# A change to a kernel

A Trainium2 kernel in Tile. Each change is traced through the code before it is run; then its result is given, and at the end why.

## The inputs

From the reference program:

~~~python
D_MODEL = 2048
BATCH = 1
SEQ = 256
DEPTH = 1
MEM_LEN = 256
RMS_EPS = 1e-6
A_HEADS = 12
A_HEAD_DIM = 128
A_WIDTH = A_HEADS * A_HEAD_DIM
MOBA_BLOCK = 256
MOBA_TOPK = 3
MOBA_Q_CHUNK = 32
REL_BUCKETS = 32
REL_MAX_DIST = 128
B_HEAD_DIM = 64
B_WIDTH = 1536
B_HEADS = B_WIDTH // B_HEAD_DIM
DECAY_LORA = max(32, int(round(1.8 * math.sqrt(D_MODEL) / 32)) * 32)
AAA_LORA = DECAY_LORA
LNX_EPS = 64e-5
C_HEADS = 4
C_HEAD_DIM = 256
C_WIDTH = C_HEADS * C_HEAD_DIM
N_BRANCHES = 3
IN_SPLITS = (3 * A_WIDTH, A_WIDTH, 3 * B_WIDTH, B_WIDTH, DECAY_LORA, AAA_LORA, C_WIDTH, C_WIDTH, N_BRANCHES * D_MODEL)
IN_WIDTH = sum(IN_SPLITS)
kernel_name = 'hybrid_moba_rwkv7_mem_block'
_first_inputs = setup_inputs
_narrow_inputs = setup_inputs
~~~

The reference program's inputs, by name, type and shape:

~~~text
x: float32 [1, 256, 2048]
mem: float32 [1, 256, 2048]
rel_bias: float32 [32, 12]
norm_g: float32 [1, 2048]
mem_norm_g: float32 [1, 2048]
w_in: float32 [1, 2048, 20672]
rw_mu_r: float32 [1, 1536]
rw_mu_k: float32 [1, 1536]
rw_mu_v: float32 [1, 1536]
rw_mu_w: float32 [1, 96]
rw_mu_a: float32 [1, 96]
rw_w0: float32 [1, 1536]
rw_w_decay2: float32 [1, 96, 1536]
rw_a0: float32 [1, 1536]
rw_w_aaa2: float32 [1, 96, 1536]
rw_k_k: float32 [1, 1536]
rw_k_a: float32 [1, 1536]
rw_r_k: float32 [1, 24, 64]
rw_lnx_w: float32 [1, 1536]
rw_lnx_b: float32 [1, 1536]
w_mem_kv: float32 [1, 2048, 2048]
w_proj_a: float32 [1, 1536, 2048]
w_proj_b: float32 [1, 1536, 2048]
w_proj_c: float32 [1, 1024, 2048]
w_out: float32 [1, 2048, 2048]
final_norm_g: float32 [2048]
~~~

## The kernel

This version passes the check below. Parts that the changes do not touch are left out, as marked.

~~~python
import math
from collections import deque
from contextlib import ExitStack
import numpy as np
import concourse.bass as bass
import concourse.tile as tile
from concourse import mybir
from concourse._compat import with_exitstack
FT = mybir.dt.float32
FR = mybir.dt.float32r
AF = mybir.ActivationFunctionType
OP = mybir.AluOpType
AX = mybir.AxisListType
T = 256
D = 2048
HA = 12
BW = 1536
NG = 6
KC = 4
CW = 256
NEG = -1.0e30
DECAY = -math.exp(-0.5)
def bucket_onehot():
    dist = 255 - np.arange(256)
    nf = np.maximum(dist, 16).astype(np.float32)
    large = 16 + (np.log(nf / np.float32(16)) / np.float32(math.log(8.0)) * np.float32(16)).astype(np.int32)
    b = np.where(dist < 16, dist, np.minimum(large, 31))
    return (np.arange(32)[:, None] == b[None, :]).astype(np.float32)
@with_exitstack
def tile_hybrid(ctx: ExitStack, tc: tile.TileContext, x, mem, rel_bias, norm_g, mem_norm_g, w_in,
# ... lines 31 to 34 left out
    const = ctx.enter_context(tc.tile_pool(name="const", bufs=1))
    big = ctx.enter_context(tc.tile_pool(name="big", bufs=1))
    wp = ctx.enter_context(tc.tile_pool(name="wp", bufs=1))
    stat = ctx.enter_context(tc.tile_pool(name="stat", bufs=2))
    psum = ctx.enter_context(tc.tile_pool(name="psum", bufs=1, space=bass.MemoryType.PSUM))
    dram = ctx.enter_context(tc.tile_pool(name="dram", bufs=1, space=bass.MemoryType.DRAM))
    ctx.enter_context(tc.manual_schedule())
    def ps_main():
        return psum.tile([128, 512], FT, name="pm", bufs=2)
    def ps_side():
        return psum.tile([128, 512], FT, name="psd", bufs=6)
    hT = big.tile([128, 16, 2, 256], FR, name="hT")
    ya = big.tile([128, 12, 256], FT, name="ya")
    yb = big.tile([128, 12, 256], FT, name="yb")
    p0 = ExitStack()
    xp = p0.enter_context(tc.tile_pool(name="xp", bufs=1))
    x_sb = xp.tile([128, 2, D], FT, name="x_sb")
    xv = x[0].rearrange("(t p) d -> p t d", p=128)
    for h in range(2):
        for t in range(2):
            cs = slice(h * D // 2, (h + 1) * D // 2)
            (nc.scalar if t else nc.sync).dma_start(x_sb[:, t, cs], xv[:, t, cs])
    ident = const.tile([128, 128], FT, name="ident")
    pool.memset(ident, 1.0)
    pool.affine_select(ident, ident, pattern=[[1, 128]], compare_op=OP.is_equal, fill=0.0,
                       base=0, channel_multiplier=-1)
    def flat(ap):
        n = 1
        for s in ap.shape:
            n *= s
        return bass.AP(tensor=ap.tensor, offset=ap.offset, ap=[[128, n // 128], [1, 128]])
    PC = {}
    def load_params(which, tag, eng):
        prow = xp.tile([128, 128], FT, name="prow" + tag)
        pool.memset(prow, 0.0)
        r0 = 0
        for nm, ap, n in which:
            if n:
                eng.dma_start(prow[r0:r0 + n, :], flat(ap))
            else:
                eng.dma_start(prow[r0:r0 + 1, 0:96], ap)
                n = 1
            PC[nm] = (tag, r0)
            r0 += n
        return prow
    par = {}
    def turn_params(prow, tag):
        p = ps_side()
        pe.transpose(p[:, 0:128], prow, ident)
        par[tag] = const.tile([128, 128], FT, name="par" + tag)
        dve.tensor_copy(par[tag], p[:, 0:128])
    def pcol(nm, i, n=128):
        tag, c = PC[nm]
        return par[tag][0:n, c + i:c + i + 1]
    prow1 = load_params((("g", norm_g, 16), ("mg", mem_norm_g, 16)), "1", nc.scalar)
    def rsqrt_a(ss, n, scale, eps, tag):
        v = stat.tile([128, n], FT, name="rs_v" + tag)
        dve.tensor_scalar(v, ss, scale, eps, op0=OP.mult, op1=OP.add)
        s = stat.tile([128, n], FT, name="rs_s" + tag)
        act.activation(s, v, AF.Sqrt)
        return v, s
    def rsqrt_b(v, s, n, tag):
        r = stat.tile([128, n], FT, name="rs_r" + tag)
        dve.reciprocal(r, s)
        dve.tensor_tensor(r, v, r, OP.mult)
        dve.tensor_tensor(s, s, r, OP.add)
        dve.tensor_scalar(s, s, 0.5, None, op0=OP.mult)
        dve.reciprocal(r, s)
        return r
    def norm_T(src, g_nm, dst, scr_pool, mid=None):
        ss = stat.tile([128, 2], FT, name="nt_ss")
        sp = stat.tile([128, 2, 2], FT, name="nt_sp")
        H = D // 2
        for h in range(2):
            for t in range(2):
                scr = scr_pool.tile([128, H], FT, name=f"nt_scr{t}")
                q = src[:, t, h * H:(h + 1) * H]
                if t:
                    dve.scalar_tensor_tensor(scr, q, 1.0, q, op0=OP.mult, op1=OP.mult, accum_out=sp[:, t, h:h + 1])
                else:
                    act.activation(scr, q, AF.Square, accum_out=sp[:, t, h:h + 1])
            if not mid:
                yield 1
        dve.tensor_reduce(ss, sp, AX.X, OP.add)
        v, s = rsqrt_a(ss, 2, 1.0 / D, 1e-6, "n")
        rstd = rsqrt_b(v, s, 2, "n")
        for h in range(2):
            cs = slice(h * H, (h + 1) * H)
            act.activation(src[:, 0, cs], src[:, 0, cs], AF.Copy, scale=rstd[:, 0:1])
            dve.tensor_scalar(src[:, 1, cs], src[:, 1, cs], rstd[:, 1:2], None, op0=OP.mult)
        if mid:
            mid()
        yield 1
        for k in range(0, 16, 4):
            ps = []
            for b in range(2):
                p = ps_side()
                pv = p.rearrange("p (a t c) -> p a t c", a=2, t=2)
                for a in range(2):
                    for t in range(2):
                        f = k + 2 * b + a
                        pe.transpose(pv[:, a, t], src[:, t, f * 128:(f + 1) * 128], ident)
                ps.append(p)
            for i in range(4):
                g = pcol(g_nm, k + i)
                q = ps[i // 2][:, (i % 2) * 256:(i % 2) * 256 + 256]
                act.activation(dst[:, k + i, 0], q, AF.Copy, scale=g)
                dve.scalar_tensor_tensor(dst[:, k + i, 1], q, g, dst[:, k + i, 0].bitcast(FT),
                                         op0=OP.mult, op1=OP.subtract)
            yield 1
    def split(dst, src):
        act.activation(dst[:, :, 0], src, AF.Copy)
        dve.tensor_tensor(dst[:, :, 1], src, dst[:, :, 0].bitcast(FT), OP.subtract)
    flags = {}
    lanes = []
    clock = [0]
    def add_lane(gen, rest=0):
        lanes.append([clock[0] + rest, gen])
    def later(rest, fn, *a):
        def g():
            fn(*a)
            yield 1
        add_lane(g(), rest)
    def step_lanes():
        clock[0] += 1
        for ln in list(lanes):
            if ln[0] > clock[0]:
                continue
            try:
                d = next(ln[1])
                ln[0] = clock[0] + (d or 1)
            except StopIteration:
                lanes.remove(ln)
    def force(*keys):
        n = 0
        while not all(k in flags for k in keys):
            step_lanes()
            n += 1
            assert n < 3000, (keys, "stuck")
        if n:
            print("forced", n, keys)
    def drain():
        n = 0
        while lanes:
            step_lanes()
            n += 1
            assert n < 3000, "stuck"
        if n:
            print("drained", n)
    def wait(*keys):
        while not all(k in flags for k in keys):
            yield 1
    class Job:
        def __init__(self, w, c0, n, kt, a, evac, mode="fm", m=128, before=None, pre=None):
            self.w, self.c0, self.n, self.kt, self.a = w, c0, n, kt, a
            self.evac, self.mode, self.m, self.before, self.pre = evac, mode, m, before, pre
    RAWA, SPA = 3, 2
    seq = []
    at = {"dma": 0, "split": 0}
    raws, wts = {}, {}
    def issue_dma():
        i = at["dma"]
        j, c = seq[i]
        r = wp.tile([128, KC, CW], FT, name="raw", bufs=RAWA)
        W = j.w.shape[-1]
        nc.sync.dma_start(r[:, :, 0:j.n], bass.AP(tensor=j.w.tensor, offset=j.w.offset + c * KC * 128 * W + j.c0,
                                                  ap=[[W, 128], [128 * W, KC], [1, j.n]]))
        raws[i] = r
        at["dma"] += 1
    def issue_split():
        i = at["split"]
        j, c = seq[i]
        w = wp.tile([128, KC, 2, CW], FR, name="wt", bufs=SPA + 1)
        r = raws.pop(i)
        act.activation(w[:, :, 0, 0:j.n], r[:, :, 0:j.n], AF.Copy)
        dve.tensor_tensor(w[:, :, 1, 0:j.n], r[:, :, 0:j.n], w[:, :, 0, 0:j.n].bitcast(FT), OP.subtract)
        wts[i] = w
        at["split"] += 1
    def prefetch(i):
        while True:
            if at["dma"] < len(seq) and at["dma"] - at["split"] < RAWA:
                issue_dma()
            elif at["split"] < min(at["dma"], i + SPA + 1):
                issue_split()
            else:
                break
    def issue_mm(i):
        j, c = seq[i]
        if c == 0:
            if j.before:
                j.before()
            j.ps = ps_main()
        if j.pre:
            j.pre(c)
        nch = j.kt // KC
        w = wts.pop(i)
        a = j.a() if callable(j.a) else j.a
        for f in range(2):
            o = j.ps[0:j.m, f * 256:(f + 1) * 256]
            for k in range(KC):
                kt = c * KC + k
                first = c == 0 and k == 0
                last = c == nch - 1 and k == KC - 1
                if j.mode == "fm":
                    wh = w[:, k, 0, f * j.m:(f + 1) * j.m]
                    wl = w[:, k, 1, f * j.m:(f + 1) * j.m]
                    ops = ((wh, a[:, kt, 0]), (wh, a[:, kt, 1]), (wl, a[:, kt, 0]))
                else:
                    ah = a[:, kt, 0, f * 128:(f + 1) * 128]
                    al = a[:, kt, 1, f * 128:(f + 1) * 128]
# ... lines 245 to 251 left out
    def two(p):
        return p.rearrange("p (a t) -> p a t", a=2)
    w_in2, wm2 = w_in[0], w_mem_kv[0]
    QA, KA, VA, ZA = 0, 1536, 3072, 4608
    RB, KB, VB, ZB = 6144, 7680, 9216, 10752
    LW, QC, ZC, GT = 12288, 12480, 13504, 14528
    E = {}
    p1 = ExitStack()
    def open_p1():
        nm = [0]
        rw = p1.enter_context(tc.tile_pool(name="rw", bufs=1))
        E["rw"] = rw
        for k, sh in (("GS", [128, 8, 4, 128]), ("XF", [128, 8, 128]), ("X64", [64, 8, 64]),
                      ("Z16", [128, 8, 32])):
            E[k] = rw.tile(sh, FT, name=k)
        pool.memset(E["GS"][64:128, :, :, 0:64], 0.0)
        for k in ("XF", "X64", "Z16"):
            pool.memset(E[k], 0.0)
        for k, n in (("lw", 97), ("la", 96)):
            E[k] = rw.tile([n, 256], FT, name=k + "_t")
    msk = const.tile([128, 2, 128], FT, name="msk")
    tri = const.tile([128, 130], FT, name="tri")
    ind = const.tile([128, 2], FT, name="ind")
    row16 = const.tile([128, 1], FT, name="row16")
    fd = dram.tile([HA, 128, 385], FT, name="fd")
    def consts_lane():
# ... lines 278 to 280 left out
        rb = xp.tile([32, HA], FT, name="rb")
        oh = xp.tile([32, 256], FT, name="oh")
# ... lines 283 to 296 left out
        fb = xp.tile([HA, 1, 385], FT, name="fb")
# ... lines 298 to 308 left out
    def shift_lerp(dst, ps, mu, done, m=128):
        rw = E["rw"]
        n = len(mu)
        raw = rw.tile([128, 2, 257], FT, name="lraw")
        pool.memset(raw[0:m, 0:n, 0:1], 0.0)
        act.activation(raw[0:m, 0:n, 1:257], ps, AF.Copy)
        d = rw.tile([128, 2, 256], FT, name="ld")
        pool.tensor_tensor(d[0:m, 0:n], raw[0:m, 0:n, 0:256], raw[0:m, 0:n, 1:257], OP.subtract)
        def fin():
            for i in range(n):
                dve.scalar_tensor_tensor(dst[i], d[0:m, i], mu[i], raw[0:m, i, 1:257], op0=OP.mult, op1=OP.add)
            done()
        later(2, fin)
    def lora_evac(ps):
        p0.close()
        open_p1()
        pool.memset(E["lw"][96:97, :], 1.0)
        def done():
            act.activation(E["lw"][0:96], E["lw"][0:96], AF.Tanh)
            flags["lora"] = True
        shift_lerp([E["lw"][0:96], E["la"]], two(ps)[0:96], [pcol("muw", 0, 96), pcol("mua", 0, 96)], done, m=96)
    St = {}
    def rkv_evac(g, nm, mu):
        def f(ps):
            if g:
                force(("rkv_free", g - 1))
            t = E["rw"].tile([128, 2, 256], FT, name=nm)
            St[nm, g] = t
            def done():
                flags[nm, g] = True
            shift_lerp([t[:, 0], t[:, 1]], two(ps), [pcol(mu, 2 * g), pcol(mu, 2 * g + 1)], done)
        return f
    def silu_evac(g, nm, free):
        def f(ps):
            if g:
                force((free, g - 1))
            z = E["rw"].tile([128, 2, 256], FT, name=nm)
            act.activation(z, two(ps), AF.Sigmoid)
            St[nm, g] = z
            def fin():
                dve.tensor_tensor(z, two(ps), z, OP.mult)
                flags[nm, g] = True
            later(1, fin)
        return f
    def keep_evac(nm, g):
        def f(ps):
            if g:
                force(("attn", g - 1))
            t = E["rw"].tile([128, 2, 256], FT, name=nm)
            act.activation(t, two(ps), AF.Copy)
            St[nm, g] = t
            flags[nm, g] = True
        return f
    def pairs_lane(g):
        rw = E["rw"]
        c0 = g * 256
        yield from wait("lora")
        if g:
            yield from wait(("decay_free", g - 1))
        wd = rw.tile([97, 256], FT, name="wd")
        wa = rw.tile([96, 256], FT, name="wa")
# ... lines 370 to 376 left out
        sg = rw.tile([128, 2, 256], FT, name="sg")
        act.activation(sg, two(p), AF.Tanh, scale=0.5)
        yield 1
        dve.tensor_scalar(sg, sg, 0.5, 0.5, op0=OP.mult, op1=OP.add)
        p = ps_side()
        av = rw.tile([128, 2, 256], FT, name="av")
        for q in range(2):
            pe.matmul(p[:, q * 256:(q + 1) * 256], wa[:, q * 128:(q + 1) * 128], E["la"], start=True, stop=True)
        for q in range(2):
            act.activation(av[:, q], p[:, q * 256:(q + 1) * 256], AF.Tanh, scale=0.5,
                           bias=pcol("a0", 2 * g + q))
        yield 1
        dve.tensor_scalar(av, av, 0.5, 0.5, op0=OP.mult, op1=OP.add)
        ep = rw.tile([128, 2, 2, 130], FT, name="ep")
        en = rw.tile([128, 2, 2, 130], FT, name="en")
# ... lines 392 to 398 left out
        yield 1
        yield from wait(("R", g), ("K", g))
        r, k = St.pop(("R", g)), St.pop(("K", g))
        kk = rw.tile([128, 2, 256], FT, name="kk")
        km = rw.tile([128, 2, 256], FT, name="km")
# ... lines 404 to 408 left out
        sq = rw.tile([128, 2, 256], FT, name="sg")
        act.activation(sq, kk, AF.Square)
        AR = rw.tile([128, 2, 2, 2, 128], FT, name="AR", bufs=2)
        tok = rw.tile([128, 2, 4, 128], FT, name="tok", bufs=2)
        nb = rw.tile([128, 2, 2, 2], FT, name="nb", bufs=2)
        bs = rw.tile([128, 2, 2, 2], FT, name="bs", bufs=2)
        esc = rw.tile([128, 2], FT, name="esc", bufs=2)
        def c2(t):
            return t.rearrange("p q (c j) -> p q c j", c=2)
# ... lines 418 to 423 left out
        if g:
            yield from wait(("gram", g - 1))
        yield 1
        Bf = rw.tile([128, 2, 2, 128], FT, name="Bf")
        Kf = rw.tile([128, 2, 2, 128], FT, name="Kf")
# ... lines 429 to 441 left out
        yield 1
        yield from wait(("V", g))
        v = St.pop(("V", g))
        for q in range(2):
# ... lines 446 to 458 left out
    def rw_lane(g, AR, Bf, Kf, tok, nb, bs, esc):
        rw, GS, XF, X64, Z16 = (E[k] for k in ("rw", "GS", "XF", "X64", "Z16"))
        if g:
            yield from wait(("state_free", g - 1))
        units = [(c * 4 + q * 2 + h, c, q, h) for c in range(2) for q in range(2) for h in range(2)]
        for u, c, q, h in units:
# ... lines 465 to 474 left out
            if h:
                yield 1
        flags["gram", g] = True
        d1 = dram.tile([4, 8, 32, 32], FT, name="d1", bufs=2)
        d2 = dram.tile([4, 8, 32, 32], FT, name="d2", bufs=2)
        for d in range(4):
            s = slice(32 * d, 32 * d + 32)
            nc.sync.dma_start(d1[d].rearrange("u s t -> s u t"), GS[s, :, 0, s])
        NB = rw.tile([32, 32, 32], FT, name="NB")
        X = rw.tile([32, 32, 32], FT, name="X")
        tmp = rw.tile([32, 2, 64], FT, name="fs_t")
# ... lines 486 to 490 left out
        def sub(t, off, *dims):
            return bass.AP(tensor=t.tensor, offset=t.offset + off, ap=[t.ap[0], [528, 2], *dims])
        for j in range(15):
            m, n = 15 - j, j + 1
            tv = tmp[:, :, 0:m * n].rearrange("p e (i c) -> p e i c", i=m)
            dve.tensor_tensor(tv, sub(NB, 32 * j + j + 1, [1, m], [0, n]), sub(X, 32 * j, [0, m], [1, n]), OP.mult)
            xs = sub(X, 32 * (j + 1), [32, m], [1, n])
            dve.tensor_tensor(xs, xs, tv, OP.add)
            if j in (4, 9):
                yield 1
        nc.sync.dma_start(d2.rearrange("d u i c -> (d u) i c"), X)
        yield 1
        XN = rw.tile([128, 8, 32], FT, name="XN")
        XT = rw.tile([128, 8, 32], FT, name="XT")
        D4 = [slice(32 * d, 32 * d + 32) for d in range(4)]
        for d in range(4):
            nc.sync.dma_start(XN[D4[d]], d2[d].rearrange("u i c -> i u c"))
# ... lines 508 to 511 left out
        for d, s in enumerate(D4):
            for u in range(8):
                pe.matmul(pv[s, u], GS[s, u, 0, s], XN[s, u, 0:16], start=True, stop=True,
                          tile_position=(32 * d, 32 * d))
        act.activation(Z16[:, :, 0:16], pv, AF.Copy, scale=row16)
        yield 1
        p = ps_side()
        pv = p[:, 0:256].rearrange("p (w u c) -> p w u c", w=2, u=8)
        for d, s in enumerate(D4):
            for u in range(8):
                pe.matmul(pv[s, 0, u], Z16[s, u], XT[s, u, 16:32], start=True, stop=True,
                          tile_position=(32 * d, 32 * d))
                pe.matmul(pv[s, 1, u], XT[s, u], Z16[s, u, 0:16], start=True, stop=True,
                          tile_position=(32 * d, 32 * d))
        dve.tensor_tensor(XT[:, :, 16:32], XT[:, :, 16:32], pv[:, 0], OP.add)
        dve.tensor_tensor(XN[:, :, 0:16], XN[:, :, 0:16], pv[:, 1], OP.add)
        yield 1
# ... lines 529 to 532 left out
        Z = rw.tile([128, 8, 32], FT, name="Z")
# ... lines 534 to 554 left out
        Z2 = rw.tile([128, 8, 64], FT, name="Z2")
# ... lines 556 to 567 left out
        Y = rw.tile([128, 8, 64], FT, name="Y")
        S = rw.tile([128, 2, 64], FT, name="S")
        hv = [(q, h) for q in range(2) for h in range(2)]
        def by_h(t):
            return t.rearrange("p (q h) v -> p h q v", h=2)
        for c in range(2):
            W = rw.tile([128, 2, 4, 64], FT, name="W")
# ... lines 575 to 599 left out
            for h in range(2):
                p = ps_side()
                pv = p[:, 0:128].rearrange("p (q v) -> p q v", q=2)
                rows = slice(64 * h, 64 * h + 64)
                for q in range(2):
                    i = q * 2 + h
# ... lines 606 to 609 left out
                    pe.matmul(pv[:, q], GS[:, u, 1], W[:, 1, i], start=False, stop=True)
                act.activation(by_h(Y[:, c * 4:c * 4 + 4])[:, h], pv, AF.Copy)
            yield 1
        flags["state_free", g] = True
        lnw = rw.tile([128, 2, 256], FT, name="lnw")
        for i, ap in enumerate((lnx_w, lnx_b)):
            pool.dma_start(lnw[:, i], bass.AP(tensor=ap.tensor, offset=ap.offset + g * 256, ap=[[0, 128], [1, 256]]))
        mean = rw.tile([128, 8], FT, name="gn_m")
        dve.tensor_reduce(mean, Y, AX.X, OP.add)
        dve.tensor_scalar(mean, mean, 1.0 / 64, None, op0=OP.mult)
        def b64(t):
            return t.rearrange("p (u o) -> p u o", o=1).to_broadcast([128, 8, 64])
        dve.tensor_tensor(Y, Y, b64(mean), OP.subtract)
        yield 1
        Yq = rw.tile([128, 8, 64], FT, name="Yq")
        act.activation(Yq, Y, AF.Square)
        yield 1
        var = rw.tile([128, 8], FT, name="gn_v")
        dve.tensor_reduce(var, Yq, AX.X, OP.add)
        sv, ssq = rsqrt_a(var, 8, 1.0 / 64, 64e-5, "g")
        yield 1
        rstd = rsqrt_b(sv, ssq, 8, "g")
        dve.tensor_tensor(Y, Y, b64(rstd), OP.mult)
        Yc = Y.rearrange("p (c x) v -> p c (x v)", c=2)
        for i, op in ((0, OP.mult), (1, OP.add)):
            pool.tensor_tensor(Yc, Yc, lnw[:, i:i + 1].to_broadcast([128, 2, 256]), op)
        for q in range(2):
            for c in range(2):
                dve.tensor_tensor(
                    Yq[:, c * 4 + 2 * q:c * 4 + 2 * q + 2], tok[:, q, c].rearrange("p (h v) -> p h v", h=2),
                    bs[:, q, c].rearrange("p (h o) -> p h o", o=1).to_broadcast([128, 2, 64]), OP.mult)
        yield 2
        dve.tensor_tensor(Y, Y, Yq, OP.add)
        flags["pair_free", g] = True
        yield 1
        yield from wait(("zsb", g))
        p = ps_side()
        pv = p.rearrange("p (q c t) -> p q c t", q=2, c=2)
# ... lines 648 to 650 left out
        dve.tensor_tensor(yb[:, 2 * g:2 * g + 2], two(p), St.pop(("zsb", g)), OP.mult)
        flags["rw", g] = True
        yield 1
    def attn_a(g):
        rw = E["rw"]
        bias = rw.tile([128, 2, 256], FT, name="bias")
        pool.dma_start(bias, bass.AP(tensor=fd.tensor, offset=fd.offset + 2 * g * 128 * 385 + 127,
                                     ap=[[384, 128], [128 * 385, 2], [1, 256]]))
        yield from wait(("qa", g), ("ka", g))
        q, k = St[("qa", g)], St[("ka", g)]
        p1_, p0_ = ps_side(), ps_side()
# ... lines 662 to 665 left out
        s = rw.tile([128, 2, 384], FT, name="as")
# ... lines 667 to 669 left out
        mx = rw.tile([128, 2, 2], FT, name="amx", bufs=2)
        sm = rw.tile([128, 2, 2], FT, name="asm", bufs=2)
# ... lines 672 to 675 left out
        for h in range(2):
            for i, sl in parts:
                act.activation(s[:, h, sl], s[:, h, sl], AF.Exp, bias=mx[:, i, h:h + 1], accum_out=sm[:, i, h:h + 1])
        yield 1
        dve.reciprocal(sm, sm)
        for h in range(2):
            for i, sl in parts:
                dve.tensor_scalar(s[:, h, sl], s[:, h, sl], sm[:, i, h:h + 1], None, op0=OP.mult)
        yield 1
        pT = rw.tile([128, 2, 384], FT, name="pT")
        for h in range(2):
            p = ps_side()
            for i, o in ((0, 256), (1, 0), (2, 128)):
                pe.transpose(p[:, i * 128:i * 128 + 128], s[:, h, o:o + 128], ident)
            act.activation(pT[:, h], p[:, 0:384], AF.Copy)
        yield 1
        yield from wait(("va", g), ("zsa", g))
        v = St[("va", g)]
        p = ps_side()
        for h in range(2):
            pe.matmul(p[:, h * 256:h * 256 + 256], v[:, 0, h * 128:h * 128 + 128], pT[:, h, 0:256],
                      start=True, stop=False, skip_group_check=True)
            pe.matmul(p[:, h * 256 + 128:h * 256 + 256], v[:, 1, h * 128:h * 128 + 128], pT[:, h, 256:384],
                      start=False, stop=True, skip_group_check=True)
        dve.tensor_tensor(ya[:, 2 * g:2 * g + 2], two(p), St[("zsa", g)], OP.mult)
        flags["attn", g] = True
        yield 1
    norm = norm_T(x_sb, "g", hT, xp, mid=lambda: (turn_params(prow1, "1"), prefetch(0)))
    def lora_pre(c):
        if c == 0:
            next(norm)
            add_lane(consts_lane())
        next(norm)
    jobs = [Job(w_in2, LW, 192, 16, hT, lora_evac, m=96, pre=lora_pre)]
    RJ, AJ = [], []
    for g in range(NG):
        c = g * 256
        RJ += [Job(w_in2, RB + c, 256, 16, hT, rkv_evac(g, "R", "mur"), before=(lambda g=g: add_lane(pairs_lane(g)))),
               Job(w_in2, KB + c, 256, 16, hT, rkv_evac(g, "K", "muk")),
               Job(w_in2, VB + c, 256, 16, hT, rkv_evac(g, "V", "muv")),
               Job(w_in2, ZB + c, 256, 16, hT, silu_evac(g, "zsb", "rw"))]
        AJ += [Job(w_in2, QA + c, 256, 16, hT, keep_evac("qa", g)),
               Job(w_in2, KA + c, 256, 16, hT, keep_evac("ka", g), before=(lambda g=g: add_lane(attn_a(g)))),
               Job(w_in2, ZA + c, 256, 16, hT, silu_evac(g, "zsa", "attn")),
               Job(w_in2, VA + c, 256, 16, hT, keep_evac("va", g), mode="tm")]
    for g in range(NG):
        r, a = RJ[4 * g:4 * g + 4], AJ[3 * g:3 * g + 3]
        jobs += [r[0], r[1], r[2], a[0], a[1], r[3], a[2]]
    jobs += AJ[3 * NG:]
    p2 = ExitStack()
    def open_p2():
        drain()
        p1.close()
        late = ctx.enter_context(tc.tile_pool(name="late", bufs=1))
        E["ycs"] = late.tile([128, 8, 2, 256], FR, name="ycs")
        cw = p2.enter_context(tc.tile_pool(name="cw", bufs=1))
        E["cw"] = cw
        E["mT"] = cw.tile([128, 16, 2, 256], FR, name="mT")
        for k in ("qc", "zc", "kmm"):
            E[k] = cw.tile([128, 8, 256], FT, name=k)
        E["vmm"] = cw.tile([128, 2, 1024], FT, name="vmm")
        m_sb = cw.tile([128, 2, D], FT, name="m_sb")
        nc.sync.dma_start(m_sb, mem[0].rearrange("(t p) d -> p t d", p=128))
        def mem_lane():
            yield 3
            yield from norm_T(m_sb, "mg", E["mT"], cw)
            flags["mT"] = True
        add_lane(mem_lane())
    def c_evac(k, i):
        def f(ps):
            act.activation(E[k][:, 2 * i:2 * i + 2], two(ps), AF.Copy)
            flags[k, i] = True
        return f
    def zc_evac(i):
        def f(ps):
            z = E["zc"][:, 2 * i:2 * i + 2]
            act.activation(z, two(ps), AF.Sigmoid)
            def fin():
                dve.tensor_tensor(z, two(ps), z, OP.mult)
                flags["zc", i] = True
            later(1, fin)
        return f
    def vm_evac(i):
        def f(ps):
            act.activation(E["vmm"][:, :, i * 256:i * 256 + 256], two(ps), AF.Copy)
            flags["vm", i] = True
        return f
    def attn_c(h):
        cw = E["cw"]
        qc, kmm, vmm, zc = (E[k] for k in ("qc", "kmm", "vmm", "zc"))
        yield from wait(("qc", h), ("kmm", h))
        p = ps_side()
        pv = p.rearrange("p (t m) -> p t m", t=2)
        for t in range(2):
            for d in range(2):
                pe.matmul(pv[:, t], qc[:, 2 * h + d, t * 128:t * 128 + 128], kmm[:, 2 * h + d], start=(d == 0),
                          stop=(d == 1))
        mx = cw.tile([128, 4], FT, name="cmx", bufs=2)
        s = cw.tile([128, 2, 256], FT, name="cs")
        dve.tensor_reduce(mx[:, 0:2], pv, AX.X, OP.max)
        dve.tensor_scalar(mx[:, 0:2], mx[:, 0:2], -1.0 / 16, None, op0=OP.mult)
        yield 1
        for t in range(2):
            act.activation(s[:, t], pv[:, t], AF.Exp, bias=mx[:, t:t + 1], scale=1.0 / 16,
                           accum_out=mx[:, 2 + t:3 + t])
        yield 1
        dve.reciprocal(mx[:, 2:4], mx[:, 2:4])
        for t in range(2):
            dve.tensor_scalar(s[:, t], s[:, t], mx[:, 2 + t:3 + t], None, op0=OP.mult)
        yield 1
        p = ps_side()
        pv = p.rearrange("p (k t q) -> p k t q", k=2, t=2)
        for k in range(2):
            for t in range(2):
                pe.transpose(pv[:, k, t], s[:, t, k * 128:k * 128 + 128], ident)
        pT = cw.tile([128, 2, 256], FT, name="cpT")
        act.activation(pT, two(p), AF.Copy)
        yield 1
        yield from wait(("vm", h))
        p = ps_side()
        pv = p.rearrange("p (d q) -> p d q", d=2)
        for d in range(2):
            for k in range(2):
                pe.matmul(pv[:, d], vmm[:, k, h * 256 + d * 128:h * 256 + d * 128 + 128], pT[:, k],
                          start=(k == 0), stop=(k == 1))
        yt = cw.tile([128, 2, 256], FT, name="yt")
        act.activation(yt, pv, AF.Copy)
        yield from wait(("zc", h))
        yield 1
        dve.tensor_tensor(yt, yt, zc[:, 2 * h:2 * h + 2], OP.mult)
        yield 1
        split(E["ycs"][:, 2 * h:2 * h + 2], yt)
        yield 1
    def attn_c_all():
        for h in range(4):
            yield from attn_c(h)
    jobs += [Job(w_in2, QC + 256 * i, 256, 16, hT, c_evac("qc", i), before=(open_p2 if i == 0 else None)) for i in range(4)]
    jobs += [Job(wm2, 256 * i, 256, 16, lambda: E["mT"], c_evac("kmm", i),
                 before=((lambda: (force("mT"), add_lane(attn_c_all()))) if i == 0 else None)) for i in range(4)]
    jobs += [Job(wm2, 1024 + 256 * i, 256, 16, lambda: E["mT"], vm_evac(i), mode="tm") for i in range(4)]
    jobs += [Job(w_in2, ZC + 256 * i, 256, 16, hT, zc_evac(i)) for i in range(4)]
    s3 = ExitStack()
    def open_p3():
        drain()
        p2.close()
        late2 = ctx.enter_context(tc.tile_pool(name="late2", bufs=1))
        E["mg"] = late2.tile([128, 16, 2, 256], FR, name="mg")
        p3 = s3.enter_context(tc.tile_pool(name="p3", bufs=1))
        E["p3"] = p3
        for nm, n in (("a", 12), ("b", 12)):
            E["y" + nm + "s"] = p3.tile([128, n, 2, 256], FR, name="y" + nm + "s")
        def split_lane():
            for nm, y in (("a", ya), ("b", yb)):
                for i in range(0, 12, 2):
                    split(E["y" + nm + "s"][:, i:i + 2], y[:, i:i + 2])
                    yield 1
                flags["y" + nm + "s"] = True
        add_lane(split_lane())
    gates = {}
    def gate_evac(nm):
        def f(ps):
            t = E["p3"].tile([128, 2, 256], FT, name="gt" + nm)
            act.activation(t, two(ps), AF.Sigmoid)
            gates[nm] = t
        return f
    def proj_evac(nm, c):
        def f(ps):
            g = gates[nm]
            dve.tensor_tensor(g, two(ps), g, OP.mult)
            if nm == "b":
                pool.tensor_tensor(g, g, gates["a"], OP.add)
            if nm == "c":
                dve.tensor_tensor(g, g, gates["b"], OP.add)
                split(E["mg"][:, 2 * c:2 * c + 2], g)
        return f
    wps = {"a": (w_proj_a[0], 12), "b": (w_proj_b[0], 12), "c": (w_proj_c[0], 8)}
    for c in range(8):
        for i, nm in enumerate("abc"):
            jobs.append(Job(w_in2, GT + i * D + c * 256, 256, 16, hT, gate_evac(nm),
                            before=(open_p3 if c == 0 and i == 0 else None)))
        for nm in "abc":
            w, kt = wps[nm]
            jobs.append(Job(w, c * 256, 256, kt, lambda nm=nm: E["y" + nm + "s"], proj_evac(nm, c),
                            before=((lambda nm=nm: force("y" + nm + "s")) if c == 0 and nm != "c" else None)))
    def open_p4():
        s3.close()
        p4 = ctx.enter_context(tc.tile_pool(name="p4", bufs=1))
        E["p4"] = p4
        E["xo"] = p4.tile([128, 2, D], FT, name="xo")
        E["xg"] = p4.tile([128, 2, D], FT, name="xg")
        E["sso"] = p4.tile([128, 2, 8], FT, name="sso")
        E["gfin"] = p4.tile([128, 1, D], FT, name="gfin")
        nc.sync.dma_start(E["xo"], xv)
        nc.scalar.dma_start(E["gfin"], bass.AP(tensor=final_norm_g.tensor, offset=final_norm_g.offset,
                                               ap=[[0, 128], [1, D]]))
    def out_evac(c):
        def f(ps):
            cs = slice(c * 256, c * 256 + 256)
            xo = E["xo"]
            dve.tensor_tensor(xo[:, :, cs], two(ps), xo[:, :, cs], OP.add)
            s = E["p4"].tile([128, 2, 256], FT, name="osq", bufs=2)
            for t in range(2):
                act.activation(s[:, t], xo[:, t, cs], AF.Square, accum_out=E["sso"][:, t, c:c + 1])
            (dve if c == 7 else pool).tensor_tensor(E["xg"][:, :, cs], xo[:, :, cs],
                                                    E["gfin"][:, :, cs].to_broadcast([128, 2, 256]), OP.mult)
        return f
    wo = w_out[0]
    jobs += [Job(wo, c * 256, 256, 16, lambda: E["mg"], out_evac(c), mode="tm", before=(open_p4 if c == 0 else None))
             for c in range(8)]
    for j in jobs:
        for c in range(j.kt // KC):
            seq.append((j, c))
    for _ in range(RAWA):
        issue_dma()
    for i in range(len(seq)):
        if i:
            prefetch(i)
        issue_mm(i)
        step_lanes()
    ss = stat.tile([128, 2], FT, name="o_ss")
    dve.tensor_reduce(ss, E["sso"], AX.X, OP.add)
    v, s = rsqrt_a(ss, 2, 1.0 / D, 1e-6, "n")
    rstd = rsqrt_b(v, s, 2, "n")
    ov = out[0].rearrange("(t p) d -> p t d", p=128)
    xo, xg = E["xo"], E["xg"]
    for q in range(2):
        cs = slice(q * 1024, q * 1024 + 1024)
        act.activation(xo[:, 0, cs], xg[:, 0, cs], AF.Copy, scale=rstd[:, 0:1])
        dve.tensor_scalar(xo[:, 1, cs], xg[:, 1, cs], rstd[:, 1:2], None, op0=OP.mult)
        nc.scalar.dma_start(ov[:, 0, cs], xo[:, 0, cs])
        nc.sync.dma_start(ov[:, 1, cs], xo[:, 1, cs])
_INS = ['x', 'mem', 'rel_bias', 'norm_g', 'mem_norm_g', 'w_in', 'rw_mu_r', 'rw_mu_k', 'rw_mu_v', 'rw_mu_w',
        'rw_mu_a', 'rw_w0', 'rw_w_decay2', 'rw_a0', 'rw_w_aaa2', 'rw_k_k', 'rw_k_a', 'rw_r_k', 'rw_lnx_w',
        'rw_lnx_b', 'w_mem_kv', 'w_proj_a', 'w_proj_b', 'w_proj_c', 'w_out', 'final_norm_g']
_OUTS = [((1, 256, 2048), 'float32')]
def kernel(**inputs):
    import numpy as _np
    import concourse.bacc as _bacc
    import concourse.tile as _tile
    from concourse import mybir as _mybir
    from concourse.bass_utils import run_bass_kernel_spmd as _run
    nc = _bacc.Bacc("TRN2", target_bir_lowering=False, num_devices=1)
    arrays, args = {}, []
    for name in _INS + ['onehot']:
        a = bucket_onehot() if name == 'onehot' else _np.ascontiguousarray(inputs[name])
        arrays[f"in_{name}_dram"] = a
        args.append(nc.dram_tensor(f"in_{name}_dram", a.shape, _mybir.dt.from_np(a.dtype), kind="ExternalInput").ap())
    for i, (shape, dtype) in enumerate(_OUTS):
        dt = _mybir.dt.from_np(_np.dtype(dtype))
        args.append(nc.dram_tensor(f"out_{i}_dram", shape, dt, kind="ExternalOutput").ap())
# ... lines 926 to 931 left out
~~~

## The check

Each version is built for the chip and then run in the instruction-level simulator with its race detector on. The run must end, and the outputs must be finite and agree with the reference within bounds. A version can fail by a data race, a semaphore race, a deadlock, NaN or inf, wrong values, a read of memory that it has not written, or a refusal by the build. The simulator fills memory that was never written with NaN and refuses most reads of bytes that still belong to an earlier tile. Tile gives a tile its slot at its first write; tiles of one tag take their slots in the order in which the code first writes them, while other ready work may be reordered; a deadlock over slots is found when the kernel is built. The race detector takes semaphore waits and drains, with what follows from them, as order. Queue order serves between TensorE's matmuls and transposes, except in the row-tile case below; on another engine it does not order a compute instruction's write after an earlier compute instruction's read, whatever the distance. It also counts as data races, when nothing orders them, two engines on one PSUM bank and 32-partition quadrant, reads included; two matmuls from different row tiles of one tiling mode into one bank and quadrant; and two Pool instructions in which different Q7 cores both read or both write the same 16 partitions, the cores being counted from each operand's start partition. A wait on an engine's compute instruction covers its earlier compute instructions. Most reads of SBUF or PSUM bytes last written under another tensor's name are refused, padding included.

## Change 1, to the kernel above

~~~diff
--- before.py
+++ after.py
@@ -58,6 +58,13 @@
     pool.memset(ident, 1.0)
     pool.affine_select(ident, ident, pattern=[[1, 128]], compare_op=OP.is_equal, fill=0.0,
                        base=0, channel_multiplier=-1)
+    epsc = const.tile([128, 2], FT, name="epsc")
+    pool.memset(epsc[:, 0:1], 1e-6)
+    pool.memset(epsc[:, 1:2], 64e-5)
+    warm = const.tile([128, 1], FT, name="warm")
+    def load_sqrt():
+        act.activation(warm, epsc[:, 0:1], AF.Sqrt)
+    load_sqrt()
     def flat(ap):
         n = 1
         for s in ap.shape:
@@ -88,35 +95,33 @@
         return par[tag][0:n, c + i:c + i + 1]
     prow1 = load_params((("g", norm_g, 16), ("mg", mem_norm_g, 16)), "1", nc.scalar)
     def rsqrt_a(ss, n, scale, eps, tag):
+        s = stat.tile([128, n], FT, name="rs_s" + tag)
+        act.activation(s, ss, AF.Sqrt, scale=scale, bias=epsc[:, eps:eps + 1])
         v = stat.tile([128, n], FT, name="rs_v" + tag)
-        dve.tensor_scalar(v, ss, scale, eps, op0=OP.mult, op1=OP.add)
-        s = stat.tile([128, n], FT, name="rs_s" + tag)
-        act.activation(s, v, AF.Sqrt)
+        dve.tensor_scalar(v, ss, scale, (1e-6, 64e-5)[eps], op0=OP.mult, op1=OP.add)
         return v, s
     def rsqrt_b(v, s, n, tag):
         r = stat.tile([128, n], FT, name="rs_r" + tag)
         dve.reciprocal(r, s)
-        dve.tensor_tensor(r, v, r, OP.mult)
-        dve.tensor_tensor(s, s, r, OP.add)
-        dve.tensor_scalar(s, s, 0.5, None, op0=OP.mult)
-        dve.reciprocal(r, s)
+        dve.tensor_tensor(s, r, r, OP.mult)
+        dve.scalar_tensor_tensor(s, s, -0.5, v, op0=OP.mult, op1=OP.mult)
+        dve.scalar_tensor_tensor(r, s, 1.5, r, op0=OP.add, op1=OP.mult)
         return r
-    def norm_T(src, g_nm, dst, scr_pool, mid=None):
+    def norm_T(src, g_nm, dst, scr, mid=None):
         ss = stat.tile([128, 2], FT, name="nt_ss")
         sp = stat.tile([128, 2, 2], FT, name="nt_sp")
         H = D // 2
         for h in range(2):
             for t in range(2):
-                scr = scr_pool.tile([128, H], FT, name=f"nt_scr{t}")
                 q = src[:, t, h * H:(h + 1) * H]
                 if t:
-                    dve.scalar_tensor_tensor(scr, q, 1.0, q, op0=OP.mult, op1=OP.mult, accum_out=sp[:, t, h:h + 1])
+                    dve.scalar_tensor_tensor(scr[:, t], q, 1.0, q, op0=OP.mult, op1=OP.mult, accum_out=sp[:, t, h:h + 1])
                 else:
-                    act.activation(scr, q, AF.Square, accum_out=sp[:, t, h:h + 1])
+                    act.activation(scr[:, t], q, AF.Square, accum_out=sp[:, t, h:h + 1])
             if not mid:
                 yield 1
         dve.tensor_reduce(ss, sp, AX.X, OP.add)
-        v, s = rsqrt_a(ss, 2, 1.0 / D, 1e-6, "n")
+        v, s = rsqrt_a(ss, 2, 1.0 / D, 0, "n")
         rstd = rsqrt_b(v, s, 2, "n")
         for h in range(2):
             cs = slice(h * H, (h + 1) * H)
@@ -214,7 +219,7 @@
         while True:
             if at["dma"] < len(seq) and at["dma"] - at["split"] < RAWA:
                 issue_dma()
-            elif at["split"] < min(at["dma"], i + SPA + 1):
+            elif at["split"] < min(at["dma"], i + SPA + 1, 2 * i + 1):
                 issue_split()
             else:
                 break
@@ -357,7 +362,7 @@
             t = E["rw"].tile([128, 2, 256], FT, name=nm)
             act.activation(t, two(ps), AF.Copy)
             St[nm, g] = t
-            flags[nm, g] = True
+            later(1, lambda: flags.update({(nm, g): True}))
         return f
     def pairs_lane(g):
         rw = E["rw"]
@@ -496,7 +501,7 @@
             dve.tensor_tensor(tv, sub(NB, 32 * j + j + 1, [1, m], [0, n]), sub(X, 32 * j, [0, m], [1, n]), OP.mult)
             xs = sub(X, 32 * (j + 1), [32, m], [1, n])
             dve.tensor_tensor(xs, xs, tv, OP.add)
-            if j in (4, 9):
+            if j % 3 == 2:
                 yield 1
         nc.sync.dma_start(d2.rearrange("d u i c -> (d u) i c"), X)
         yield 1
@@ -626,7 +631,7 @@
         yield 1
         var = rw.tile([128, 8], FT, name="gn_v")
         dve.tensor_reduce(var, Yq, AX.X, OP.add)
-        sv, ssq = rsqrt_a(var, 8, 1.0 / 64, 64e-5, "g")
+        sv, ssq = rsqrt_a(var, 8, 1.0 / 64, 1, "g")
         yield 1
         rstd = rsqrt_b(sv, ssq, 8, "g")
         dve.tensor_tensor(Y, Y, b64(rstd), OP.mult)
@@ -700,7 +705,7 @@
         dve.tensor_tensor(ya[:, 2 * g:2 * g + 2], two(p), St[("zsa", g)], OP.mult)
         flags["attn", g] = True
         yield 1
-    norm = norm_T(x_sb, "g", hT, xp, mid=lambda: (turn_params(prow1, "1"), prefetch(0)))
+    norm = norm_T(x_sb, "g", hT, xp.tile([128, 2, D // 2], FT, name="nt_scr"), mid=lambda: (turn_params(prow1, "1"), issue_split()))
     def lora_pre(c):
         if c == 0:
             next(norm)
@@ -720,7 +725,7 @@
                Job(w_in2, VA + c, 256, 16, hT, keep_evac("va", g), mode="tm")]
     for g in range(NG):
         r, a = RJ[4 * g:4 * g + 4], AJ[3 * g:3 * g + 3]
-        jobs += [r[0], r[1], r[2], a[0], a[1], r[3], a[2]]
+        jobs += [r[0], r[1], r[2], a[0], a[1], a[2], r[3]]
     jobs += AJ[3 * NG:]
     p2 = ExitStack()
     def open_p2():
@@ -738,13 +743,13 @@
         nc.sync.dma_start(m_sb, mem[0].rearrange("(t p) d -> p t d", p=128))
         def mem_lane():
             yield 3
-            yield from norm_T(m_sb, "mg", E["mT"], cw)
+            yield from norm_T(m_sb, "mg", E["mT"], E["vmm"])
             flags["mT"] = True
         add_lane(mem_lane())
     def c_evac(k, i):
         def f(ps):
             act.activation(E[k][:, 2 * i:2 * i + 2], two(ps), AF.Copy)
-            flags[k, i] = True
+            later(1, lambda: flags.update({(k, i): True}))
         return f
     def zc_evac(i):
         def f(ps):
@@ -758,7 +763,7 @@
     def vm_evac(i):
         def f(ps):
             act.activation(E["vmm"][:, :, i * 256:i * 256 + 256], two(ps), AF.Copy)
-            flags["vm", i] = True
+            later(1, lambda: flags.update({("vm", i): True}))
         return f
     def attn_c(h):
         cw = E["cw"]
@@ -771,7 +776,7 @@
                 pe.matmul(pv[:, t], qc[:, 2 * h + d, t * 128:t * 128 + 128], kmm[:, 2 * h + d], start=(d == 0),
                           stop=(d == 1))
         mx = cw.tile([128, 4], FT, name="cmx", bufs=2)
-        s = cw.tile([128, 2, 256], FT, name="cs")
+        s = cw.tile([128, 2, 256], FT, name="cs", bufs=2)
         dve.tensor_reduce(mx[:, 0:2], pv, AX.X, OP.max)
         dve.tensor_scalar(mx[:, 0:2], mx[:, 0:2], -1.0 / 16, None, op0=OP.mult)
         yield 1
@@ -788,7 +793,7 @@
         for k in range(2):
             for t in range(2):
                 pe.transpose(pv[:, k, t], s[:, t, k * 128:k * 128 + 128], ident)
-        pT = cw.tile([128, 2, 256], FT, name="cpT")
+        pT = cw.tile([128, 2, 256], FT, name="cpT", bufs=4)
         act.activation(pT, two(p), AF.Copy)
         yield 1
         yield from wait(("vm", h))
@@ -798,7 +803,7 @@
             for k in range(2):
                 pe.matmul(pv[:, d], vmm[:, k, h * 256 + d * 128:h * 256 + d * 128 + 128], pT[:, k],
                           start=(k == 0), stop=(k == 1))
-        yt = cw.tile([128, 2, 256], FT, name="yt")
+        yt = cw.tile([128, 2, 256], FT, name="yt", bufs=2)
         act.activation(yt, pv, AF.Copy)
         yield from wait(("zc", h))
         yield 1
@@ -806,12 +811,9 @@
         yield 1
         split(E["ycs"][:, 2 * h:2 * h + 2], yt)
         yield 1
-    def attn_c_all():
-        for h in range(4):
-            yield from attn_c(h)
     jobs += [Job(w_in2, QC + 256 * i, 256, 16, hT, c_evac("qc", i), before=(open_p2 if i == 0 else None)) for i in range(4)]
     jobs += [Job(wm2, 256 * i, 256, 16, lambda: E["mT"], c_evac("kmm", i),
-                 before=((lambda: (force("mT"), add_lane(attn_c_all()))) if i == 0 else None)) for i in range(4)]
+                 before=((lambda: (force("mT"), [add_lane(attn_c(h)) for h in range(4)])) if i == 0 else None)) for i in range(4)]
     jobs += [Job(wm2, 1024 + 256 * i, 256, 16, lambda: E["mT"], vm_evac(i), mode="tm") for i in range(4)]
     jobs += [Job(w_in2, ZC + 256 * i, 256, 16, hT, zc_evac(i)) for i in range(4)]
     s3 = ExitStack()
@@ -845,8 +847,11 @@
             if nm == "b":
                 pool.tensor_tensor(g, g, gates["a"], OP.add)
             if nm == "c":
-                dve.tensor_tensor(g, g, gates["b"], OP.add)
-                split(E["mg"][:, 2 * c:2 * c + 2], g)
+                m = E["mg"][:, 2 * c:2 * c + 2]
+                gb = gates["b"]
+                later(1, lambda: dve.tensor_tensor(g, g, gb, OP.add))
+                later(2, lambda: act.activation(m[:, :, 0], g, AF.Copy))
+                later(3, lambda: dve.tensor_tensor(m[:, :, 1], g, m[:, :, 0].bitcast(FT), OP.subtract))
         return f
     wps = {"a": (w_proj_a[0], 12), "b": (w_proj_b[0], 12), "c": (w_proj_c[0], 8)}
     for c in range(8):
@@ -861,6 +866,7 @@
         s3.close()
         p4 = ctx.enter_context(tc.tile_pool(name="p4", bufs=1))
         E["p4"] = p4
+        load_sqrt()
         E["xo"] = p4.tile([128, 2, D], FT, name="xo")
         E["xg"] = p4.tile([128, 2, D], FT, name="xg")
         E["sso"] = p4.tile([128, 2, 8], FT, name="sso")
@@ -868,6 +874,10 @@
         nc.sync.dma_start(E["xo"], xv)
         nc.scalar.dma_start(E["gfin"], bass.AP(tensor=final_norm_g.tensor, offset=final_norm_g.offset,
                                                ap=[[0, 128], [1, D]]))
+    def by_g(c):
+        cs = slice(c * 256, c * 256 + 256)
+        pool.tensor_tensor(E["xg"][:, :, cs], E["xo"][:, :, cs],
+                           E["gfin"][:, :, cs].to_broadcast([128, 2, 256]), OP.mult)
     def out_evac(c):
         def f(ps):
             cs = slice(c * 256, c * 256 + 256)
@@ -875,9 +885,13 @@
             dve.tensor_tensor(xo[:, :, cs], two(ps), xo[:, :, cs], OP.add)
             s = E["p4"].tile([128, 2, 256], FT, name="osq", bufs=2)
             for t in range(2):
-                act.activation(s[:, t], xo[:, t, cs], AF.Square, accum_out=E["sso"][:, t, c:c + 1])
-            (dve if c == 7 else pool).tensor_tensor(E["xg"][:, :, cs], xo[:, :, cs],
-                                                    E["gfin"][:, :, cs].to_broadcast([128, 2, 256]), OP.mult)
+                if c == 7 and t:
+                    dve.scalar_tensor_tensor(s[:, t], xo[:, t, cs], 1.0, xo[:, t, cs], op0=OP.mult, op1=OP.mult,
+                                             accum_out=E["sso"][:, t, c:c + 1])
+                else:
+                    act.activation(s[:, t], xo[:, t, cs], AF.Square, accum_out=E["sso"][:, t, c:c + 1])
+            if c < 7:
+                by_g(c)
         return f
     wo = w_out[0]
     jobs += [Job(wo, c * 256, 256, 16, lambda: E["mg"], out_evac(c), mode="tm", before=(open_p4 if c == 0 else None))
@@ -894,10 +908,11 @@
         step_lanes()
     ss = stat.tile([128, 2], FT, name="o_ss")
     dve.tensor_reduce(ss, E["sso"], AX.X, OP.add)
-    v, s = rsqrt_a(ss, 2, 1.0 / D, 1e-6, "n")
+    v, s = rsqrt_a(ss, 2, 1.0 / D, 0, "n")
     rstd = rsqrt_b(v, s, 2, "n")
     ov = out[0].rearrange("(t p) d -> p t d", p=128)
     xo, xg = E["xo"], E["xg"]
+    by_g(7)
     for q in range(2):
         cs = slice(q * 1024, q * 1024 + 1024)
         act.activation(xo[:, 0, cs], xg[:, 0, cs], AF.Copy, scale=rstd[:, 0:1])
~~~

### Trace

1. Hunks in order.
- `epsc`, `warm`, `load_sqrt`: new const tiles, two Pool memsets and an early Sqrt.
- `rsqrt_a`/`rsqrt_b`: Sqrt with fused scale and bias, then one Newton step.
- `norm_T`: the caller supplies `scr`.
- `prefetch`: cap `2 * i + 1`.
- `keep_evac`, `c_evac`, `vm_evac`: flags raised through `later(1, ...)`.
- Solver yields at `j % 3 == 2`.
- `rsqrt_a` index 1 for "g"; `nt_scr` as one [128,2,1024] tile; `issue_split()` in `mid`.
- Job order `a[2], r[3]`.
- mem norm scratch is `E["vmm"]`.
- `cs` bufs 2, `cpT` bufs 4, `yt` bufs 2; four `attn_c` lanes in place of one.
- The last sum and split of `proj_evac` are delayed by 1, 2 and 3 steps.
- `open_p4` preloads Sqrt; `by_g`; DVE takes one of the last squares; `by_g(7)` at the end.

2. Is `epsc` complete before its readers? Two Pool memsets write columns 0 and 1 under that name, and the Sqrt reads `epsc[:, eps:eps + 1]` with eps 0 or 1. Both columns are [128,1] fp32, which is a legal pointer bias for ScalarE. `warm` is written and never read.

3. Is the Newton step correct? With r=1/s and v=s², `s = r*r`, then `s = -0.5*s*v`, then `r = (s+1.5)*r` gives r(1.5-0.5vr²), the rsqrt step. `s` in place has matching elements. The value holds.

4. Can the split cap starve a matmul? `mid` splits chunk 0 and `issue_mm(0)` pops `wts[0]`. At i=1 the bound is min(dma, 4, 3), so chunks 1 and 2 are split; at i=2 it is min(dma, 5, 5); a middle trip is bound by i+3. At most three `wt` are alive, as `SPA + 1` gives. `issue_split` in `mid` finds `raws[0]` from the three initial DMAs. No starvation.

5. Does `r[3]` after `a[2]` form a circle? For g=1, `AJ[3:6]` is VA0, QA1, KA1. QA1 forces ("attn",0), which needs va0 and zsa0, both already evacuated; the delayed va0 flag is raised by `step_lanes`. For g=2, ZA1 and VA1 precede QA2. ("zsb", g) still comes before any R job of g+1. Nothing here is circular in the printed lines; parts of `pairs_lane` and `attn_a` are left out.

6. Does the vmm scratch collide? `norm_T` writes [128,2,1024] into `E["vmm"]`, whose shape is identical. `force("mT")` completes the norm before the first kmm job, and `vm_evac` comes later still. No collision.

7. Space in phase 2, per partition: hT 32768, ya and yb 24576, raw 12288, wt 24576, ycs 16384, mT 32768, qc/zc/kmm 24576, vmm 8192, m_sb 16384, cs 4096, cpT 8192, yt 4096 sum to 208896. Const holds about 3.2 KB (ident, two or so `par` tiles, msk, tri, small ones), stat and cmx about 0.6 KB. That is about 212.8 KB against roughly 212992 bytes. It is very tight, seems to fit, and cannot be settled to the byte because some `load_params` calls are unseen.

8. Slots of the four lanes. Each kmm job takes 4 steps, so lane h+1 starts about 4 steps after lane h. `cs` lives from the second step through the transposes, two yields later: two slots suffice. `cpT` lives until `wait(("vm", h))`; all kmm jobs precede all vm jobs, so four are alive, and there are four slots.

9. `yt` has two slots. Does each one leave before the third is written? Each lane does `act.activation(yt, pv, AF.Copy)`, then `yield from wait(("zc", h))`, and only then reads yt in `dve.tensor_tensor(yt, yt, zc...)` and `split`. Job order is QC ×4, kmm ×4, vm ×4, ZC ×4.
- vm0 is evacuated after its fourth chunk; its flag rises by the delayed lane and lane 0 writes yt0, then parks on ("zc",0).
- vm1, 4 steps later: lane 1 writes yt1 and parks.
- vm2, 4 more steps: lane 2 issues the activation into yt2, needing a third slot.
- ("zc",0) is set only after vm3's four chunks and ZC0's four chunks. So yt0's multiply and its `split`, which starts with `act.activation(dst[:, :, 0], src, AF.Copy)`, are issued well after the yt2 activation.

10. Does anything let yt0 go early? yt2's write needs yt0's slot; that slot's release depends on all accessors of yt0, among them an ACT copy behind yt2 in the ACT queue. The Trainium skill states that the ScalarE queue is strict FIFO. The Sigmoid that makes zc0 is on ACT as well, also behind yt2. So ACT waits at yt2 for work that sits after it. The kernel enters `tc.manual_schedule()`, which points to the order as written; only a scheduler that moved the ZC evacuation ahead of yt2 could avoid the circle. The old `attn_c_all` ran one head wholly before the next, so one yt slot was enough; that serialisation is removed.

11. Delayed tail of `proj_evac`. `g`, `gb` and `m` are bound per call. For c=7 the first delayed call runs in the same step's `step_lanes`, but the second and third run after out chunks 0 and 1. `open_p4` does `s3.close()` before out chunk 0 without a `drain()`, so `g` from pool p3 is used after its pool closes. mg tiles 14 and 15 are first read in out chunk 3, so that order holds. Whether use after closing is refused cannot be settled from the printed lines; it is a second hazard.

12. `by_g`: xg column 7 is written by Pool after xo's DVE write and before the final scaling reads xg. The DVE square writes `s[:, 1]` and `sso[:, 1, 7]`, both with matching shapes. No fault there.

13. Weighing: the yt circle follows from printed loop counts, two slots against four tiles parked until ZC. The closed p3 pool and the tight space are possible but less sure. The expectation is that the build reports a deadlock over slots at yt's third tile.

Verdict before the run: it deadlocks (chance of passing: 12 in 100).

### Result

The version deadlocked.

~~~text
DeadlockException: Deadlock detected!
Tile raw_10940 (needed by I-10941, InstDMACopy from kernel.py::205) is waiting for a slot of tag 'raw' (without tag= or offset=, a tile's tag is its name) of pool 'wp' (bufs=3); all of that tag's slots are held by raw_10844, raw_10873, raw_10903.
Tile yt_10935 (needed by I-10936, InstActivation from kernel.py::807) is waiting for a slot of tag 'yt' (without tag= or offset=, a tile's tag is its name) of pool 'cw' (bufs=2); all of that tag's slots are held by yt_10685, yt_10810.
If the tiles on a line above must be live at the same time, raise bufs= for their tag or give some of them another tag.
  line 941, in kernel: with _tile.TileContext(nc) as tc:
~~~

## Trying a fix

Steps 9 and 10 found this: `yt_10935` (I-10936, line 807) is the third head's tile, while `yt_10685` and `yt_10810` hold both slots. The `raw_10940` line likely follows from it. Head h's `qc` columns are dead by then. Step 11's late use after `s3.close()` is mended too.

~~~diff
--- before.py
+++ after.py
@@ -804,5 +804,5 @@
                 pe.matmul(pv[:, d], vmm[:, k, h * 256 + d * 128:h * 256 + d * 128 + 128], pT[:, k],
                           start=(k == 0), stop=(k == 1))
-        yt = cw.tile([128, 2, 256], FT, name="yt", bufs=2)
+        yt = qc[:, 2 * h:2 * h + 2]
         act.activation(yt, pv, AF.Copy)
         yield from wait(("zc", h))
@@ -864,4 +864,5 @@
                             before=((lambda nm=nm: force("y" + nm + "s")) if c == 0 and nm != "c" else None)))
     def open_p4():
+        drain()
         s3.close()
         p4 = ctx.enter_context(tc.tile_pool(name="p4", bufs=1))
~~~

Each head's result now has its own [128, 2, 256] part of `qc`, whose last read is that head's score matmuls, so no copy waits for a slot freed behind it. Phase 2 needs 4096 bytes less per partition. The `drain()` issues the last two delayed `mg` writes before their pool closes. The risk left is a fault in later code that the deadlock hid, or a value bound; the patched order itself looks safe. Chance of passing: 85 in 100.

The patched version passed the check.

The run confirms that the `yt` circle is gone, though the patched version was not run on a chip. The patch cures it and keeps the four lanes. No run tested the `drain()` alone, so its need is unproven; it gives up the spacing of the last two delayed writes. In the forecast, "before their pool closes" misnames the pool: `mg` lies in `late2`, and the tile from the closing `p3` is `g`.

## Why change 1 failed

Tile frees a slot only after every accessor of its tile, and the Trainium skill gives ScalarE a strict FIFO queue. Under `tc.manual_schedule()`, a write there must not wait for a slot whose release needs a later ScalarE instruction. Before the change `attn_c_all` finished one head, `split` included, before the next wrote `yt`, so one slot sufficed.

On a chip. The build stops while the instructions are being ordered, so no program exists and nothing reaches a chip.

The trace in hindsight. Steps 9 and 10 decided the case and hold.

Step 11 holds in "the second and third run after out chunks 0 and 1": for c=7 `add_lane` sets the due step to `clock[0] + rest`, and `step_lanes` advances the clock before it compares.

The closed-pool doubt of step 11 was not run to an end, because the patched version drains the lanes before `s3.close()`. On the space of step 7: the patched version drops the two `yt` slots, so its sum is 204800 bytes.

To carry over. When sequential lanes become concurrent, count for each tag the tiles first written before the last use of the oldest one, in the order in which the code issues them, and compare that with `bufs`. Under `tc.manual_schedule()`, a tile too many is a deadlock where the release of every tile that holds one of the tag's slots needs something queued behind the write that waits.
